# A change to a kernel

A Trainium2 kernel in Tile. Each change is traced through the code before it is run; then its result is given, and at the end why.

## The inputs

From the reference program:

~~~python
D_MODEL = 2048
BATCH = 1
SEQ = 128
DEPTH = 2
DEC_BATCH = 1
DEC_SEQ = 256
PAST_LEN = 128
GRID_W = 64
N_FNO_LAYERS = (DEPTH + 1) // 2
N_SSD_LAYERS = DEPTH // 2
FNO_WIDTH = 2 * D_MODEL
FNO_GROUPS = 16
FNO_GROUP_DIM = FNO_WIDTH // FNO_GROUPS
SSD_WIDTH = 2 * D_MODEL
SSD_HEAD_DIM = 64
SSD_HEADS = SSD_WIDTH // SSD_HEAD_DIM
SSD_GROUPS = 8
SSD_D_STATE = 128
SSD_CONV_W = 5
SSD_CONV_DIM = SSD_WIDTH + 2 * SSD_GROUPS * SSD_D_STATE
SSD_IN_DIM = SSD_WIDTH + SSD_CONV_DIM + 2 * SSD_HEADS
CHUNK = 128
DEEPNORM_ALPHA = (2 * DEPTH) ** 0.25
DEEPNORM_BETA = (8 * DEPTH) ** -0.25
LN_EPS = 1e-5
kernel_name = "fnet_ssd_hybrid_diffusion_step"
_drawn_inputs = setup_inputs
def setup_inputs(seed: int = 0) -> dict:
    key = jax.random.key(seed)
    ks = jax.random.split(key, 24)
    f32 = jnp.float32
    nrm = lambda k, s, sc: jax.random.normal(k, s, f32) * sc
    dt0 = jnp.exp(jax.random.uniform(ks[14], (N_SSD_LAYERS, 2, SSD_HEADS), f32,
                                     math.log(1e-3), math.log(1e-1)))
    return {
        "x_prompt": nrm(ks[0], (BATCH, SEQ, D_MODEL), 1.0),
        "x_sample": nrm(ks[1], (DEC_BATCH, DEC_SEQ, D_MODEL), 1.0),
        "state_ssd_ctx": nrm(ks[2], (DEC_BATCH, N_SSD_LAYERS, 2, SSD_HEADS, SSD_HEAD_DIM, SSD_D_STATE), 0.1),
        "c": nrm(ks[3], (DEC_BATCH, D_MODEL), 1.0),
        "c_ctx": nrm(ks[4], (D_MODEL,), 1.0),
        "w_ada": nrm(ks[5], (DEPTH, D_MODEL, 3 * D_MODEL), 0.5 * D_MODEL ** -0.5),
        "b_ada": nrm(ks[6], (DEPTH, 3 * D_MODEL), 0.02),
        "ln_g": 1.0 + nrm(ks[7], (DEPTH, D_MODEL), 0.02),
        "ln_b": nrm(ks[8], (DEPTH, D_MODEL), 0.02),
        "fno_w_in": nrm(ks[9], (N_FNO_LAYERS, D_MODEL, 2 * FNO_WIDTH), D_MODEL ** -0.5),
        "fno_w_out": nrm(ks[10], (N_FNO_LAYERS, FNO_WIDTH, D_MODEL), DEEPNORM_BETA * FNO_WIDTH ** -0.5),
        "ssd_w_in": nrm(ks[11], (N_SSD_LAYERS, D_MODEL, SSD_IN_DIM), D_MODEL ** -0.5),
        "ssd_conv_w": nrm(ks[12], (N_SSD_LAYERS, SSD_CONV_W, SSD_CONV_DIM), SSD_CONV_W ** -0.5),
        "ssd_conv_b": nrm(ks[13], (N_SSD_LAYERS, SSD_CONV_DIM), 0.02),
        "ssd_dt_bias": dt0 + jnp.log(-jnp.expm1(-dt0)),
        "ssd_a_log": jnp.log(jax.random.uniform(ks[15], (N_SSD_LAYERS, 2, SSD_HEADS), f32, 1.0, 16.0)),
        "ssd_d": 1.0 + nrm(ks[16], (N_SSD_LAYERS, SSD_HEADS), 0.1),
        "ssd_norm_w": 1.0 + nrm(ks[17], (N_SSD_LAYERS, SSD_WIDTH), 0.02),
        "ssd_w_out": nrm(ks[18], (N_SSD_LAYERS, SSD_WIDTH, D_MODEL), DEEPNORM_BETA * SSD_WIDTH ** -0.5),
    }
def setup_inputs(seed=0):
    import zlib
    import numpy as np
    out = dict(_drawn_inputs(seed))
    spreads = {}
    factors = {'state_ssd_ctx': 4.463, 'ssd_d': 8.0, 'ssd_norm_w': 8.0}
    for name, (base, spread) in spreads.items():
        noise = np.random.default_rng([zlib.crc32(name.encode()), seed]).standard_normal(out[name].shape)
        drawn = base * np.exp(spread * noise) if base else spread * noise
        out[name] = __import__('jax').numpy.asarray(drawn.astype(out[name].dtype))
    for name, factor in factors.items():
        out[name] = (out[name] * factor).astype(out[name].dtype)
    return out
~~~

## The kernel

This version passes the check below. Parts that the changes do not touch are left out, as marked.

~~~python
# ... lines 1 to 4 stand in the diff
from concourse import mybir
F32 = mybir.dt.float32
F32R = mybir.dt.float32r
AF = mybir.ActivationFunctionType
ALU = mybir.AluOpType
PSUM = bass.MemoryType.PSUM
DRAM = bass.MemoryType.DRAM
D = 2048
# ... lines 13 to 19 stand in the diff
NEG = -float(2.0 ** 100)
LTINY = 60.0 * math.log(2.0)
class Builder:
    def __init__(self, tc, a):
        self.tc, self.nc, self.a = tc, tc.nc, a
# ... lines 25 to 31 stand in the diff
        self.n += 1
        return f"{s}_{self.n}"
    def bank(self):
        return self.pps.tile([128, 512], F32, tag="ps", name=self.nm("ps"))
    def slot(self, pool, tag, dt=F32, shape=(128, T)):
        return pool.tile(list(shape), dt, tag=tag, name=self.nm(tag))
    def split(self, src, pool, tagh, tagl, n):
        nc = self.nc
        hi = pool.tile([128, n], F32R, tag=tagh, name=self.nm(tagh))
        lo = pool.tile([128, n], F32R, tag=tagl, name=self.nm(tagl))
        self.split_to(src, hi, lo)
        return hi, lo
    def split_to(self, src, hi, lo):
        self.nc.scalar.copy(hi, src)
        self.nc.vector.tensor_tensor(lo, src, hi.bitcast(F32), op=ALU.subtract)
    def unit(self, src):
        if self.pre:
# ... lines 49 to 59 stand in the diff
            next(self.adaq, None)
        return out
    def pop(self):
        if self.pend:
# ... lines 64 to 72 stand in the diff
        n = len(terms)
        for i, (lh, ll, rh, rl) in enumerate(terms):
            nc.tensor.matmul(out, lh, rh, start=start and i == 0, stop=False)
            nc.tensor.matmul(out, lh, rl, start=False, stop=False)
            nc.tensor.matmul(out, ll, rh, start=False, stop=stop and i == n - 1)
    def const(self, name, pool, shape, rounded=False):
        t = pool.tile(list(shape), F32, tag="c_" + name, name="c_" + name)
        self.nc.sync.dma_start(t, self.a[name])
        return t
    def run(self):
        tc = self.tc
        with tc.tile_pool(name="cst", bufs=1) as self.pc, tc.tile_pool(
            name="raw", bufs=4
        ) as self.praw, tc.tile_pool(name="hl", bufs=3) as self.phl, tc.tile_pool(
            name="hp", bufs=32
        ) as self.ph, tc.tile_pool(
            name="pps", bufs=8, space=PSUM
        ) as self.pps, tc.tile_pool(
            name="drm", bufs=1, space=DRAM
        ) as self.pd:
            self.setup()
            self.layer0()
            self.layer1()
    def setup(self):
        nc, pc, pd = self.nc, self.pc, self.pd
        self.ident = self.const("ident", pc, (128, 128))
# ... lines 99 to 103 left out
        self.cT = pc.tile([128, KT, 2], F32, tag="cT", name="cT")
        nc.sync.dma_start(self.cT, self.a["cT"])
        nc.scalar.activation(self.cT, self.cT, AF.Silu)
        self.mod = [pc.tile([128, KT, 4], F32, tag=f"mod{i}", name=f"mod{i}") for i in range(2)]
        self.xres = [pd.tile([128, D], F32, tag=f"xres{i}", name=f"xres{i}") for i in range(3)]
# ... lines 109 to 111 left out
    def newton_start(self, pool, var, n, tg="", eng=None):
        eng = eng or self.nc.vector
        v, y, q = (pool.tile([128, n], F32, tag=x + tg, name=self.nm(x)) for x in ("rv", "ry", "rq"))
        eng.tensor_scalar(v, var, EPS, None, op0=ALU.add)
        self.nc.scalar.activation(q, v, AF.Sqrt)
        return v, y, q, eng
    def newton_end(self, vyq):
# ... lines 119 to 122 left out
        eng.tensor_scalar(q, q, -0.5, 1.5, op0=ALU.mult, op1=ALU.add)
        eng.tensor_tensor(y, y, q, op=ALU.mult)
        return y
    def newton_rstd(self, pool, var, n, tg="", eng=None):
        return self.newton_end(self.newton_start(pool, var, n, tg, eng))
    def norm(self, pool, x, out):
# ... lines 129 to 137 left out
        for i in range(2):
            c = slice(1024 * i, 1024 * i + 1024)
            nc.scalar.activation(out[:, c], x[:, c], AF.Identity, bias=nb[:, 0:1], scale=rstd[:, 0:1])
    def to_hT(self, pool, xs, kts, mod, hT):
        nc = self.nc
        for kt in kts:
            ps = self.bank()
            for t in range(3):
                nc.tensor.transpose(ps[:, 128 * t : 128 * t + 128], xs[t][:, 128 * kt : 128 * kt + 128], self.ident)
            hm = pool.tile([128, T], F32, tag="hm", name=self.nm("hm"), bufs=3)
            nc.vector.tensor_scalar(hm[:, 0:128], ps[:, 0:128], mod[:, kt, 2:3], mod[:, kt, 0:1], op0=ALU.mult, op1=ALU.add)
            nc.scalar.activation(hm[:, 128:T], ps[:, 128:T], AF.Identity, bias=mod[:, kt, 1:2], scale=mod[:, kt, 3:4])
            hT[kt] = self.split(hm, self.ph, "h", "h", T)
    def arr1_unit(self, bank, t, lhs, unit, kt0, first, last):
        nc = self.nc
        wh, wl = unit
        c = slice(128 * t, 128 * t + 128)
        for i in range(2):
            rh, rl = wh[:, 512 * i : 512 * i + 512], wl[:, 512 * i : 512 * i + 512]
            lh, ll = lhs(kt0 + i)
            nc.tensor.matmul(bank, lh[:, c], rh, start=first and i == 0, stop=False)
            nc.tensor.matmul(bank, lh[:, c], rl, start=False, stop=False)
            nc.tensor.matmul(bank, ll[:, c], rh, start=False, stop=last and i == 1)
    def arr1_chunk(self, banks, lhs, src, nk, tail=0):
        held = []
        ts = sorted(banks) if isinstance(banks, dict) else range(3)
        for kp in range(nk):
            u = self.unit(src[kp])
            lhs(2 * kp), lhs(2 * kp + 1)
            if kp >= nk - tail:
                held.append((kp, u))
                continue
            for t in ts:
                self.arr1_unit(banks[t], t, lhs, u, 2 * kp, kp == 0, kp == nk - 1)
        for t in ts:
            for kp, u in held:
                self.arr1_unit(banks[t], t, lhs, u, 2 * kp, kp == 0, kp == nk - 1)
    def arr2_tile(self, src, hT):
        nc = self.nc
        ps = self.bank()
        o = ps[:, 0:T]
        for half in range(2):
            wh, wl = self.unit(src[half])
            if half == 1:
                self.pop()
            for i in range(8):
                kt = 8 * half + i
                c = slice(128 * i, 128 * i + 128)
                hh, hl = hT[kt]
                nc.tensor.matmul(o, wh[:, c], hh, start=kt == 0, stop=False)
                nc.tensor.matmul(o, wh[:, c], hl, start=False, stop=False)
                nc.tensor.matmul(o, wl[:, c], hh, start=False, stop=kt == KT - 1)
        return o
    def layer0(self):
# ... lines 192 to 251 stand in the diff
                ps2[:, 0:8].rearrange("p (k t c) -> p k t c", t=2, c=2),
                bada[:, 2 * e : 2 * e + 2, :].unsqueeze(3).to_broadcast([128, 2, 2, 2]),
                op=ALU.add,
            )
            nc.vector.tensor_scalar(mq[:, :, 2:4], mq[:, :, 2:4], 1.0, None, op0=ALU.add)
        def load_x(t):
            x = pool.tile([128, D], F32, tag=f"x{t}", name=f"x{t}")
            nc.sync.dma_start(x, a["xin"][t])
            if t:
                for s in range(4):
                    c = slice(512 * (s % 2), 512 * (s % 2) + 512)
                    ps = self.bank()
                    if s < 2:
                        nc.tensor.matmul(ps, ohr[:, 128 * t - 128 : 128 * t], posr[:, c], start=True, stop=True)
                    else:
                        nc.tensor.matmul(ps, ohc, posc[:, c], start=True, stop=True)
                    xc = x[:, 512 * s : 512 * s + 512]
                    nc.vector.tensor_tensor(xc, xc, ps, op=ALU.add)
            xn = pool.tile([128, D], F32, tag=f"xn{t}", name=f"xn{t}")
# ... lines 271 to 281 stand in the diff
            units = ada(e)
            for i in range(9):
                try:
                    next(units)
                except StopIteration as stop:
                    m8 = stop.value
                    break
                if e == 0 and i in (0, 2, 4):
                    raw_x.append(load_x(i // 2))
                if e and i == 0:
# ... lines 292 to 306 stand in the diff
        hi = pool.tile([128, n], F32R, tag=name + "h", name=name + "h")
        lo = pool.tile([128, n], F32R, tag=name + "l", name=name + "l")
# ... lines 309 to 315 stand in the diff
        ks1 = self.rconst("dfts1", pool, 512)
        ks = (ks0, ks1)
# ... lines 318 to 333 stand in the diff
                hi = pool.tile([128, 2, 2, 128], F32R, tag="eoh", name=self.nm("eoh"), bufs=3)
                lo = pool.tile([128, 2, 2, 128], F32R, tag="eol", name=self.nm("eol"), bufs=3)
                nc.scalar.copy(hi, f)
                nc.vector.tensor_tensor(lo, f, hi.bitcast(F32), op=ALU.subtract)
                eo.append((hi, lo))
            sz, EO = [], []
            for i in range(4):
                m = 4 * j + i
                if i == 2:
                    for gg in range(2):
                        EO.append(self.token_dft(pool, eo, gg, kp_, ks))
                zp = self.arr2_tile(a["wz"][m], hT)
                t = pool.tile([128, T], F32, tag="sz", name=self.nm("sz"), bufs=4)
                nc.scalar.activation(t, zp, AF.Silu)
                sz.append(t)
            for i in range(4):
                m = 4 * j + i
                (eh, el), (oh, ol) = EO[i // 2]
                py = self.bank()
                ce = slice(128 * (i % 2), 128 * (i % 2) + 128)
                co = slice(256 + 128 * (i % 2), 384 + 128 * (i % 2))
                self.mm3(
# ... lines 356 to 362 stand in the diff
        nc = self.nc
        A, B, C = self.bank(), self.bank(), self.bank()
        E = [(eo[t][0][:, 0, gg], eo[t][1][:, 0, gg]) for t in range(3)]
        O = [(eo[t][0][:, 1, gg], eo[t][1][:, 1, gg]) for t in range(3)]
        def seg(k, lo, hi):
            return k[0][:, lo:hi], k[1][:, lo:hi]
        self.mm3(A[:, 0:256], [E[0] + seg(kp_, 0, 256)])
        self.mm3(A[:, 256:512], [E[1] + seg(ks[0], 0, 256), E[2] + seg(ks[1], 0, 256)])
        self.mm3(B[:, 0:256], [O[0] + seg(kp_, 128, 384)])
        self.mm3(B[:, 256:512], [O[1] + seg(ks[0], 256, 512), O[2] + seg(ks[1], 256, 512)])
        self.mm3(C[:, 0:256], [O[1] + seg(ks[0], 0, 256), O[2] + seg(ks[1], 0, 256)])
        eh = pool.tile([128, T], F32R, tag="EO", name=self.nm("EO"), bufs=8)
        el = pool.tile([128, T], F32R, tag="EO", name=self.nm("EO"), bufs=8)
        nc.scalar.copy(eh, A[:, 128:512])
        nc.vector.tensor_tensor(el, A[:, 128:512], eh.bitcast(F32), op=ALU.subtract)
        of = pool.tile([128, T], F32, tag="of", name=self.nm("of"), bufs=1)
        nc.scalar.copy(of, B[:, 128:512])
        nc.vector.tensor_copy(of[0:1, 0:128], B[0:1, 0:128])
        nc.vector.tensor_copy(of[0:1, 128:T], C[0:1, 0:256])
        oh = pool.tile([128, T], F32R, tag="EO", name=self.nm("EO"), bufs=8)
        ol = pool.tile([128, T], F32R, tag="EO", name=self.nm("EO"), bufs=8)
        nc.scalar.copy(oh, of)
        nc.vector.tensor_tensor(ol, of, oh.bitcast(F32), op=ALU.subtract)
        return (eh, el), (oh, ol)
    def ada_stream(self, pool):
# ... lines 388 to 390 left out
        for v in range(4):
            for hf in range(2):
# ... lines 393 to 399 left out
                for kt in range(KT if vh < 7 else KT - GK):
                    w = pool.tile([128, 1024], F32, tag="rawa", name=self.nm("wada"), bufs=2)
                    nc.sync.dma_start(w, a["wada1"][vh, kt])
                    for c in range(2):
                        nc.vector.scalar_tensor_tensor(acc[c], w, self.cT[:, kt, c : c + 1], acc[c], op0=ALU.mult, op1=ALU.add)
                    if kt == KT - 1 and vh < 7:
                        for c in range(2):
                            hi, lo = self.split(acc[c], self.phl, "whi", "wlo", 1024)
                            for s in range(2):
                                row = pool.tile([1, 512], F32, tag="arow", name=self.nm("arow"))
                                ps = self.bank()
                                k = slice(512 * s, 512 * s + 512)
                                nc.tensor.matmul(ps, onesr, hi[:, k], start=True, stop=False)
                                nc.tensor.matmul(ps, onesr, lo[:, k], start=False, stop=True)
                                nc.scalar.copy(row, ps[0:1, :])
# ... lines 415 to 417 left out
    def mod1_cols(self, pool):
# ... lines 419 to 424 left out
        ps = self.bank()
        nc.tensor.transpose(ps[:, 0:64], rows, self.ident[0:64, 0:64])
        m = self.mod[1]
        nc.scalar.copy(m, ps[:, 0:64].rearrange("p (j k) -> p k j", j=4))
        nc.vector.tensor_scalar(m[:, :, 2:4], m[:, :, 2:4], 1.0, None, op0=ALU.add)
    def out_proj(self, pool, lhs, w, xres, layer, vgate, rms):
# ... lines 431 to 434 left out
        def load_gate(n):
            cs = slice(512 * n, 512 * n + 512)
            gate[n] = pool.tile([128, 2, 512], F32, tag="gb", name=self.nm("gb"), bufs=2)
            for c in range(2):
                nc.gpsimd.dma_start(gate[n][:, c, :], self.modrow[vgate][c : c + 1, cs].to_broadcast([128, 512]))
        def evac(n, t, bank):
            cs = slice(512 * n, 512 * n + 512)
            tm = pool.tile([128, 512], F32, tag="tm", name=self.nm("tm"), bufs=1)
            gt = gate[n][:, min(t, 1), :]
            if rms is None:
                nc.vector.tensor_tensor(tm, bank, gt, op=ALU.mult)
            else:
                nc.vector.scalar_tensor_tensor(tm, bank, rs[:, t : t + 1], gt, op0=ALU.mult, op1=ALU.mult)
            nc.vector.tensor_tensor(r[t][:, cs], r[t][:, cs], tm, op=ALU.add)
            nc.vector.bn_stats(st[t][:, n, :], r[t][:, cs])
        for n in range(2):
            load_gate(n)
            banks = [self.bank() for _ in range(3)]
            self.arr1_chunk(banks, lhs, w[n], 16)
            if n == 0:
                for t in range(3):
                    nc.sync.dma_start(r[t], xres[t])
                    nc.vector.tensor_scalar(r[t], r[t], ALPHA, None, op0=ALU.mult)
                rs = rms() if rms is not None else None
            for t in range(3):
                evac(n, t, banks[t])
        load_gate(2)
        banks = [self.bank() for _ in range(3)]
        first = self.bank()
        for kp in range(16):
            u = self.unit(w[2][kp])
            for t in range(3):
                self.arr1_unit(banks[t], t, lhs, u, 2 * kp, kp == 0, kp == 15)
            self.arr1_unit(first, 0, lhs, self.unit(w[3][kp]), 2 * kp, kp == 0, kp == 15)
        load_gate(3)
        for _ in self.adaq:
# ... lines 471 to 473 left out
        for k, (row, hf) in enumerate([(0, 0), (1, 0), (0, 1), (1, 1)]):
            p, tg, nb = (self.pa, "rawa", 2) if layer == 0 and k > 1 else (pool, f"gain{k}", 1)
            t = p.tile([128, 1024], F32, tag=tg, name=self.nm("gain"), bufs=nb)
# ... lines 477 to 479 left out
        for t in range(3):
            evac(2, t, banks[t])
        evac(3, 0, first)
        xn = {0: self.post_norm(pool, r[0], st[0], gain, 0, layer)}
        banks = {t: self.bank() for t in (1, 2)}
        self.arr1_chunk(banks, lhs, w[3], 16, 3)
        if layer == 0:
            return self.close0(pool, evac, banks, r, st, gain, xn)
        for t in (1, 2):
            evac(3, t, banks[t])
            self.post_norm(pool, r[t], st[t], gain, t, layer)
    def close0(self, pool, evac, banks, r, st, gain, xn):
        tc, nc = self.tc, self.nc
        halves = [slice(1024 * i, 1024 * i + 1024) for i in range(2)]
        hm, mv, nt, rstd = {}, {}, {}, {}
        st2 = {t: pool.tile([128, 4, 6], F32, tag=f"st2{t}", name=self.nm("st2")) for t in (1, 2)}
        def start(t):
            evac(3, t, banks[t])
# ... lines 498 to 500 left out
        def scale(t, hf):
            x = r[t][:, halves[hf]]
            nc.vector.scalar_tensor_tensor(x, x, mv[t][:, 0:1], gain[0, hf], op0=ALU.subtract, op1=ALU.mult)
        def shift(t, hf):
            x = r[t][:, halves[hf]]
            nc.vector.scalar_tensor_tensor(x, x, rstd[t][:, 0:1], gain[1, hf], op0=ALU.mult, op1=ALU.add)
        def junk():
            return pool.tile([128, 1024], F32, tag="gb", name=self.nm("junk"), bufs=2)
# ... lines 509 to 511 left out
        with tc.manual_schedule(engines={mybir.EngineType.DVE, mybir.EngineType.Activation, mybir.EngineType.Pool}):
# ... lines 513 to 523 left out
            nc.gpsimd.tensor_scalar(mean, s1[:, 0, 0:1], s1[:, 0, 1:2], -1.0 / D, op0=ALU.add, op1=ALU.mult)
# ... lines 525 to 531 left out
            nc.gpsimd.tensor_scalar(var, s1[:, 2, 0:1], s1[:, 2, 1:2], 1.0 / D, op0=ALU.add, op1=ALU.mult)
# ... lines 533 to 539 left out
            x1 = [self.pa.tile([128, 1024], F32, tag="rawa", name=self.nm("xn"), bufs=2) for _ in range(2)]
# ... lines 541 to 552 left out
            pre = [self.unit(self.a["wi"][0][0])]
# ... lines 554 to 557 left out
            nc.vector.tensor_scalar(x2[1], r[2][:, halves[1]], mv2[:, 0:1], y2[:, 0:1], op0=ALU.subtract, op1=ALU.mult)
# ... lines 559 to 562 left out
            hi = {}
            for kt in range(KT + 1):
                if kt == 5:
                    pre.append(self.unit(self.a["wi"][0][1]))
                if kt < KT - 5:
                    t2.send(1)
                if kt < KT:
                    hi[kt] = self.slot(self.ph, "h", F32R)
                    nc.scalar.copy(hi[kt], hm[kt])
                if kt:
                    lo = self.slot(self.ph, "h", F32R)
                    nc.vector.tensor_tensor(lo, hm[kt - 1], hi[kt - 1].bitcast(F32), op=ALU.subtract)
                    self.hT[kt - 1] = hi[kt - 1], lo
# ... lines 576 to 579 left out
    def hm_tile(self, t, xn, hm):
        nc, mod = self.nc, self.mod[1]
        c = slice(128 * t, 128 * t + 128)
        s, b = (2, 0) if t == 0 else (3, 1)
        ps4 = []
        for k4 in range(4):
            ps4.append(self.bank())
# ... lines 587 to 590 left out
        for kt in range(KT):
            if t == 0:
                hm[kt] = self.pg.tile([128, T], F32, tag="g", name=self.nm("hm"))
            q = 128 * (kt % 4)
            p = ps4[kt // 4][:, q : q + 128]
            if t and kt // 4 % 2 == 0:
                nc.vector.tensor_scalar(hm[kt][:, c], p, mod[:, kt, s : s + 1], mod[:, kt, b : b + 1], op0=ALU.mult, op1=ALU.add)
# ... lines 598 to 602 left out
    def last_gate(self, pool):
        nc, a = self.nc, self.a
        ps = self.bank()
        rows = [slice(32 * s, 32 * s + 2) for s in range(2)]
        for kt in range(KT - GK, KT):
            p, tg = (self.praw, "raw") if kt < KT - GK + 4 else (self.phl, ("whi", "wlo")[kt % 2])
            w = p.tile([128, 1024], F32, tag=tg, name=self.nm("wg"))
            nc.sync.dma_start(w, a["wada1"][7, kt])
            for s in range(2):
                nc.tensor.matmul(ps[rows[s], :], self.cT[:, kt, :], w[:, 512 * s : 512 * s + 512], start=kt == KT - GK, stop=False)
        for c in range(2):
            for s in range(2):
                nc.tensor.matmul(ps[rows[s], :], self.pick[:, 1 - c : 3 - c], self.gacc[c][:, 512 * s : 512 * s + 512], start=False, stop=c == 1)
        def evac():
            b = pool.tile([34, 512], F32, tag="tm", name="grow", bufs=1)
            for s in range(2):
                nc.scalar.copy(b[rows[s], :], ps[rows[s], :])
                nc.sync.dma_start(self.modrow[3][:, 1024 + 512 * s : 1536 + 512 * s], b[rows[s], :])
        return evac
    def post_norm(self, pool, r, st, gain, t, layer):
# ... lines 623 to 627 left out
        for hf in range(2):
            c = slice(1024 * hf, 1024 * hf + 1024)
            x = r[:, c]
            nc.vector.scalar_tensor_tensor(x, x, mv[:, 0:1], gain[0, hf], op0=ALU.subtract, op1=ALU.mult)
            nc.vector.scalar_tensor_tensor(x, x, rstd[:, 0:1], gain[1, hf], op0=ALU.mult, op1=ALU.add)
            if layer == 1:
                nc.sync.dma_start(a["y"][t][:, c], x)
            elif t == 2:
# ... lines 636 to 638 left out
                junk = pool.tile([128, 1024], F32, tag="gb", name=self.nm("junk"), bufs=2)
# ... lines 640 to 643 left out
        halves = [slice(1024 * i, 1024 * i + 1024) for i in range(2)]
        out = [r[:, c] for c in halves]
        if t:
            tgs, nb = (("rawa", "rawa"), 2) if t == 1 else (("acc0", "acc1"), 1)
            out = [self.pa.tile([128, 1024], F32, tag=tg, name=self.nm("xn"), bufs=nb) for tg in tgs]
        if t == 2:
# ... lines 650 to 655 left out
            nc.vector.tensor_scalar(out[1], r[:, halves[1]], mv[:, 0:1], rstd[:, 0:1], op0=ALU.subtract, op1=ALU.mult)
            return out
        mean, var, sq = st2[:, 1, 0:1], st2[:, 1, 1:2], st2[:, 2, 0:2]
        nc.gpsimd.tensor_scalar(mean, st2[:, 0, 0:1], st2[:, 0, 1:2], -1.0 / D, op0=ALU.add, op1=ALU.mult)
        for hf in range(2):
            junk = pool.tile([128, 1024], F32, tag="gb", name=self.nm("junk"), bufs=2)
            nc.scalar.activation(junk, r[:, 1024 * hf : 1024 * hf + 1024], AF.Square, bias=mean, accum_out=sq[:, hf : hf + 1])
        nc.gpsimd.tensor_scalar(var, sq[:, 0:1], sq[:, 1:2], 1.0 / D, op0=ALU.add, op1=ALU.mult)
# ... lines 664 to 669 left out
    def layer1(self):
        tc, nc, a = self.tc, self.nc, self.a
        with tc.tile_pool(name="sqp", bufs=1, side="right", reuse_waits="tile") as psq:
            sqa = psq.tile([128, T], F32, tag="sqa", name="sqa")
            nc.gpsimd.memset(sqa, 0.0)
            nw = self.const("nw", psq, (128, 32))
            with tc.tile_pool(name="l1", bufs=1, reuse_waits="tile") as pool:
                self.ssd(pool, sqa)
            with tc.tile_pool(name="l1o", bufs=1, reuse_waits="tile") as pool:
                ghl = {}
                def lhs(i):
                    if i in ghl:
                        return ghl[i]
                    gr = self.praw.tile([128, 1024], F32, tag="raw", name=self.nm("gr"))[:, 0:T]
                    nc.sync.dma_start(gr, self.gbuf[i])
                    if i < 16:
                        hi, lo = self.slot(self.ph, "h", F32R), self.slot(self.ph, "h", F32R)
                    else:
                        hi = pool.tile([128, T], F32R, tag="ghl", name=self.nm("ghl"), bufs=32)
                        lo = pool.tile([128, T], F32R, tag="ghl", name=self.nm("ghl"), bufs=32)
                    nc.scalar.activation(hi, gr, AF.Copy, scale=nw[:, i : i + 1])
                    nc.vector.scalar_tensor_tensor(lo, gr, nw[:, i : i + 1], hi.bitcast(F32), op0=ALU.mult, op1=ALU.subtract)
                    ghl[i] = (hi, lo)
                    return ghl[i]
                def rms():
                    ps = self.bank()
                    for t in range(3):
                        nc.tensor.matmul(ps[:, 2 * t : 2 * t + 2], sqa[:, 128 * t : 128 * t + 128], self.ones, start=True, stop=True)
                    v = pool.tile([128, 3], F32, tag="rmsv", name="rmsv")
                    nc.vector.tensor_scalar(v, ps[:, 0:6].rearrange("p (t c) -> p t c", c=2)[:, :, 0], 1.0 / W, None, op0=ALU.mult)
                    return self.newton_rstd(pool, v, 3)
                self.out_proj(pool, lhs, a["wo1"], self.x1res, 1, 3, rms)
    def dt_stage(self, pool, tp):
        nc, a, hT = self.nc, self.a, self.hT
        dtb = self.const("dtb", pool, (128, 2))
# ... lines 705 to 709 left out
        nc.scalar.copy(win, wraw)
# ... lines 711 to 714 left out
        ps = self.arr2_tile(a["wi"][0], hT)
        xd, p, q, e, dt = (tmp(x) for x in ("xd", "p", "q", "e", "dt"))
        nc.scalar.activation(xd, ps, AF.Identity, bias=dtb[:, 0:1])
        av = tp.tile([128, 1], F32, tag="av", name="av")
        def softplus0():
# ... lines 720 to 724 left out
            nc.vector.tensor_scalar(p, e, 2.0, None, op0=ALU.add)
            nc.vector.reciprocal(q, p)
        def softplus1():
# ... lines 728 to 730 left out
            for k in (15, 13, 11):
                nc.vector.scalar_tensor_tensor(p, p, 1.0 / k, q, op0=ALU.add, op1=ALU.mult)
        def softplus2():
            for k in (9, 7, 5, 3):
                nc.vector.scalar_tensor_tensor(p, p, 1.0 / k, q, op0=ALU.add, op1=ALU.mult)
            nc.vector.tensor_scalar(e, e, 2.0, None, op0=ALU.mult)
            nc.vector.scalar_tensor_tensor(p, p, 1.0, e, op0=ALU.add, op1=ALU.mult)
            nc.vector.scalar_tensor_tensor(dt, xd, 0.0, p, op0=ALU.max, op1=ALU.add)
            nc.vector.tensor_scalar(e, dt, av[:, 0:1], None, op0=ALU.mult)
        def log_dt():
            nc.vector.tensor_scalar(q, dt, float(2.0 ** -60), None, op0=ALU.max)
            nc.scalar.activation(q, q, AF.Ln)
            nc.vector.tensor_scalar(xd, xd, LTINY, 0.0, op0=ALU.add, op1=ALU.min)
            nc.vector.tensor_tensor(q, q, xd, op=ALU.add)
# ... lines 745 to 750 left out
    def dt_rest(self, pool, tp, st, tmp, trif, win, dt, q, e):
        nc = self.nc
        pt = self.bank()
# ... lines 754 to 756 left out
        nc.scalar.copy(daT, pt[:, 0:T])
        yield
        pa = self.bank()
        c0, c1, c2 = slice(0, 128), slice(128, 256), slice(256, 384)
        F, B = slice(0, 64), slice(64, 128)
        tf, on, tb = trif[:, 0, :], trif[:, 1, :], trif[:, 2, :]
# ... lines 763 to 774 left out
        nc.scalar.copy(acs, pa[:, 0:T])
        v = tmp("v")
        nc.vector.tensor_tensor(v, q, acs, op=ALU.subtract)
# ... lines 778 to 784 left out
        for x, hi, lo in ((acs, ah, al), (v, vh, vl)):
            nc.scalar.copy(hi, x)
            nc.vector.tensor_tensor(lo, x, hi.bitcast(F32), op=ALU.subtract)
        yield
        pw = self.bank()
        nc.tensor.transpose(pw[:, 0:128], ws, self.ident)
        wtok = pool.tile([128, 128], F32, tag="wtok", name="wtok")
        nc.scalar.copy(wtok, pw[:, 0:128])
        bias = self.const("kbias", pool, (128, 2))
        R, L = {}, {}
        st.update(wtok=wtok, R=R, L=L)
        for d in range(2):
            if d == 1:
                yield
            for qd in range(2):
                w4 = win[:, 2 * d + qd, :]
                for (dst, hi, lo, j0, bc, tg) in ((R, ah, al, 0, 0, "R"), (L, vh, vl, 16, 1, "L")):
                    pr = self.bank()
                    nc.tensor.matmul(pr[:, 0:T], w4[:, 24 - j0 : 152 - j0], hi, start=True, stop=False)
                    nc.tensor.matmul(pr[:, 0:T], w4[:, 16 - j0 : 144 - j0], lo, start=False, stop=True)
                    t = pool.tile([128, T], F32R, tag=f"{tg}{d}{qd}", name=f"{tg}{d}{qd}")
                    nc.scalar.activation(t, pr[:, 0:T], AF.Identity, bias=bias[:, bc : bc + 1])
                    dst[d, qd] = t
    def ssd(self, pool, sqa):
        tc, nc, a, hT = self.tc, self.nc, self.a, self.hT
        with tc.tile_pool(name="ssdw", bufs=1, side="right", reuse_waits="tile") as wp:
            st = self.dt_stage(pool, wp)
            self.groups(pool, wp, sqa, st)
    def groups(self, pool, wp, sqa, st):
        nc, a, hT = self.nc, self.a, self.hT
        ind = self.const("ind", pool, (128, 6))
        masks = [self.const("maskf", pool, (128, 128)), self.const("maskb", pool, (128, 128))]
# ... lines 817 to 819 left out
        nc.scalar.copy(sel, kr)
        cw = self.const("convw", pool, (128, 48, 6))
        dsk = self.const("dsk", pool, (128, 32))
# ... lines 823 to 849 left out
        for g in range(8):
# ... lines 851 to 853 left out
            for i in range(6):
                ps = self.arr2_tile(a["wi"][1 + 10 * g + i], hT)
                cb = cbuf[ci % NB]
                ci += 1
                nc.scalar.copy(cb[:, 2:130], ps[:, 0:128])
                nc.scalar.copy(cb[:, 132:388], ps[:, 128:T])
# ... lines 860 to 862 left out
                for k in (0, 1, 3, 4):
                    nc.vector.scalar_tensor_tensor(acc, cb[:, k : k + 386], w[:, k : k + 1], acc, op0=ALU.mult, op1=ALU.add)
                nc.scalar.activation(xbc[:, i, 0:128], acc[:, 0:128], AF.Silu)
                nc.scalar.activation(xbc[:, i, 128:T], acc[:, 130:386], AF.Silu)
                self.pop()
# ... lines 868 to 871 left out
            for i in range(4):
                ps = self.arr2_tile(a["wi"][7 + 10 * g + i], hT)
                nc.scalar.copy(zs[:, i, :], ps)
                if i == 3:
                    nc.scalar.activation(zs, zs, AF.Silu)
                self.pop()
        while pend:
            self.pop()
    def ssd_pieces(self, pool, wp, g, xbc, zs, s0, Kx, dts, masks, sel, dsk, sqa):
        nc, a = self.nc, self.a
        q, gi = g // 4, g % 4
        rows = slice(32 * gi, 32 * gi + 32)
        st = {}
        def prep0():
            Bt, Ct = xbc[:, 4, :], xbc[:, 5, :]
            p1, p2 = self.bank(), self.bank()
# ... lines 888 to 892 left out
            nc.scalar.copy(cbt[:, 0:2, :], p2[:, 0:256])
            nc.scalar.copy(cbt[:, 2:6, :], p1)
            st["cb"] = cbt
            st["xt"] = wp.tile([128, 4, 3, 128], F32, tag="xt", name=self.nm("xt"), bufs=1)
        def prep1(i0):
            def f():
                for i in (i0, i0 + 1):
                    p = self.bank()
                    for t in range(3):
                        nc.tensor.transpose(p[:, 128 * t : 128 * t + 128], xbc[:, i, 128 * t : 128 * t + 128], self.ident)
                    nc.scalar.copy(st["xt"][:, i], p[:, 0:T])
            return f
        blocks = [(0, 0, (0, 1), 0), (1, 1, (0, 1), 2), (1, 2, (0,), 3), (2, 1, (1,), 4), (2, 2, (0, 1), 5)]
        def expo(hh, bi):
            def f():
                ms = st.setdefault(("m", hh), {})
                for (sc, lc, dirs, cbi) in blocks[bi : bi + 1]:
                    es = []
                    for d in dirs:
                        p = self.bank()
# ... lines 913 to 921 left out
                        if sc == lc:
                            nc.vector.tensor_tensor(
# ... lines 924 to 926 left out
                                op=ALU.add,
# ... lines 928 to 933 left out
                    if len(es) == 2:
                        nc.gpsimd.tensor_tensor(es[0], es[0], es[1], op=ALU.add)
# ... lines 936 to 943 left out
        def ypiece(hp):
            def f():
                ms, xt = st["m", hp // 2], st["xt"]
                R = dts["R"]
                py = self.bank()
# ... lines 949 to 958 left out
                po, pe = self.bank(), self.bank()
                for d in range(2):
                    k = slice(256 * d, 256 * d + 256)
# ... lines 962 to 968 left out
                nc.vector.scalar_tensor_tensor(y, xbc[:, hp, :], dsk[:, ct : ct + 1], py[:, 0:T], op0=ALU.mult, op1=ALU.add)
                nc.gpsimd.tensor_tensor(ee[:, 0], ee[:, 0], ee[:, 1], op=ALU.add)
                nc.vector.tensor_tensor(y[:, 128:T], y[:, 128:T], ee[:, 0], op=ALU.add)
# ... lines 972 to 974 left out
                nc.gpsimd.tensor_tensor(sqa, sqa, sq, op=ALU.add)
                nc.gpsimd.dma_start(self.gbuf[ct], y)
            return f
        def states(d):
            def f():
# ... lines 980 to 987 left out
                p = self.bank()
# ... lines 989 to 997 left out
                nc.scalar.copy(so, p)
# ... lines 999 to 1001 left out
        return (
            [prep0, prep1(0), prep1(2)]
            + ex[0]
            + [ex[1][0], ypiece(0), ypiece(1)]
            + ex[1][1:]
            + [states(0), ypiece(2), ypiece(3), states(1)]
        )
def _pos_parts():
    f = np.float32
    dim = D // 2
    omega = (f(1.0) / (f(10000.0) ** (np.arange(dim // 2, dtype=f) / f(dim / 2)))).astype(f)
    def sc(pos):
        ang = pos.astype(f)[:, None] * omega[None, :]
        return np.concatenate([np.sin(ang), np.cos(ang)], axis=-1).astype(f)
    return sc(np.arange(4)), sc(np.arange(64))
def _shape_constants():
    f = np.float32
    c = {}
    c["posr"], c["posc"] = _pos_parts()
    tk = np.arange(256)
# ... lines 1022 to 1032 stand in the diff
        th = 2.0 * np.pi * ((i[:, None] * i[None, :]) % n) / n
        return np.cos(th) / np.sqrt(n), np.sin(th) / np.sqrt(n)
    cp, sp = dft(128)
    c["dftp"] = np.concatenate([sp, cp, sp], 1).astype(f)
    cs, ss = dft(256)
    both = np.concatenate([cs, ss], 1).astype(f)
    c["dfts0"], c["dfts1"] = both[:128].copy(), both[128:].copy()
    alt = np.where(np.arange(256) % 2 == 0, 1.0, -1.0)
    ce, co = cs[:128].copy(), -ss[:128]
    ce[0] = (1.0 + alt) / 32.0
    co[0] = (1.0 - alt) / 32.0
    c["dftc"] = np.concatenate([ce, co], 1).astype(f)
    i = np.arange(128)
    le = (i[:, None] <= i[None, :]).astype(f)
    c["tri"] = np.stack([le, np.ones((128, 128), f), le.T], 1)
    c["maskf"] = np.where(i[:, None] <= i[None, :], 0.0, NEG).astype(f)
    c["maskb"] = np.where(i[:, None] >= i[None, :], 0.0, NEG).astype(f)
    win = np.zeros((128, 4, 152), f)
    for d in range(2):
        for q in range(2):
            for gi in range(4):
# ... lines 1054 to 1056 left out
    kb = np.zeros((128, 2), f)
# ... lines 1058 to 1060 left out
    ind = np.zeros((128, 6), f)
# ... lines 1062 to 1064 left out
    sel = np.zeros((128, 4, 2, 64), f)
# ... lines 1066 to 1071 left out
def layout(x_prompt, x_sample, state_ssd_ctx, c, c_ctx, w_ada, b_ada, ln_g, ln_b, fno_w_in,
# ... lines 1073 to 1077 left out
    o["cT"] = cc(np.stack([c_ctx, c[0]], -1).reshape(KT, 128, 2).transpose(1, 0, 2))
    w = w_ada[0][:, : 2 * D].reshape(4, 4, 128, 2, 8, 256)
    o["wada0"] = cc(w.transpose(4, 3, 0, 2, 1, 5)).reshape(8, 2, 4, 128, 1024)
    o["badaT"] = cc(b_ada[0][: 2 * D].reshape(2, KT, 128).transpose(2, 1, 0))
    vs = [(0, 2), (1, 0), (1, 1), (1, 2)]
    o["wada1"] = cc(np.stack([w_ada[l][:, v * D : v * D + D].reshape(KT, 128, 2, 1024).transpose(2, 0, 1, 3) for l, v in vs])).reshape(8, KT, 128, 1024)
    o["bada1"] = cc(np.stack([b_ada[l][v * D : v * D + D] for l, v in vs])).reshape(8, 1024)
    o["ln"] = cc(np.stack([ln_g[0], ln_b[0], ln_g[1], ln_b[1]]))
# ... lines 1086 to 1094 left out
    o["wu"] = arr1(wi[:, :W][:, cols], 8)
# ... lines 1096 to 1100 left out
    order = [np.arange(dc, dc + 128)]
    for g in range(8):
        order += [xc + 512 * g + np.arange(512), bc + 128 * g + np.arange(128), cn + 128 * g + np.arange(128), zc + 512 * g + np.arange(512)]
    o["wi"] = arr2(wi[:, np.concatenate(order)])
    cw = np.concatenate([ssd_conv_w[0], ssd_conv_b[0][None]], 0)
    order = []
    for g in range(8):
        order += [512 * g + np.arange(512), W + 128 * g + np.arange(128), W + 1024 + 128 * g + np.arange(128)]
    o["convw"] = cc(cw[:, np.concatenate(order)].reshape(6, 48, 128).transpose(2, 1, 0))
    o["dtb"] = cc(np.stack([ssd_dt_bias[0].reshape(128), ssd_a_log[0].reshape(128)], -1))
# ... lines 1111 to 1117 left out
def kernel(**inputs):
    import concourse.bacc as bacc
    from concourse.bass_utils import run_bass_kernel_spmd
# ... lines 1121 to 1136 left out
~~~

## The check

Each version is built for the chip and then run in the instruction-level simulator with its race detector on. The run must end, and the outputs must be finite and agree with the reference within bounds. A version can fail by a data race, a semaphore race, a deadlock, NaN or inf, wrong values, a read of memory that it has not written, or a refusal by the build. The simulator fills memory that was never written with NaN and refuses most reads of bytes that still belong to an earlier tile. Tile gives a tile its slot at its first write; tiles of one tag take their slots in the order in which the code first writes them, while other ready work may be reordered; a deadlock over slots is found when the kernel is built. The race detector takes semaphore waits and drains, with what follows from them, as order. Queue order serves between TensorE's matmuls and transposes, except in the row-tile case below; on another engine it does not order a compute instruction's write after an earlier compute instruction's read, whatever the distance. It also counts as data races, when nothing orders them, two engines on one PSUM bank and 32-partition quadrant, reads included; two matmuls from different row tiles of one tiling mode into one bank and quadrant; and two Pool instructions in which different Q7 cores both read or both write the same 16 partitions, the cores being counted from each operand's start partition. A wait on an engine's compute instruction covers its earlier compute instructions. Most reads of SBUF or PSUM bytes last written under another tensor's name are refused, padding included.

## Change 1, to the kernel above

~~~diff
--- before.py
+++ after.py
@@ -1,4 +1,5 @@
 import math
+from contextlib import ExitStack
 import numpy as np
 import concourse.bass as bass
 import concourse.tile as tile
@@ -13,7 +14,9 @@
 KT = 16
 W = 4096
 GK = 8
-HX = 3
+XR = 4
+UJ = 4
+RF, RW = 0.9, 0.6
 T = 384
 ALPHA = 4.0 ** 0.25
 EPS = 1e-5
@@ -25,7 +28,7 @@
         self.n = 0
         self.rate = self.debt = 0.0
         self.adaq = iter(())
-        self.xraw, self.alt = None, False
+        self.xraw, self.alt = None, 3
         self.pend = []
         self.pre = []
     def nm(self, s):
@@ -49,11 +52,7 @@
             return self.pre.pop(0)
         raw = self.rawt("raw")
         self.nc.sync.dma_start(raw, src)
-        if self.xraw is not None and self.alt:
-            out = [self.xraw.tile([128, 1024], F32R, tag=tg, name=self.nm(tg), bufs=HX) for tg in ("xwhi", "xwlo")]
-            self.split_to(raw, *out)
-        else:
-            out = self.split(raw, self.phl, "whi", "wlo", 1024)
+        out = self.split(raw, self.phl, "whi", "wlo", 1024)
         self.debt += self.rate
         while self.debt >= 1.0:
             self.debt -= 1.0
@@ -64,9 +63,9 @@
             self.pend.pop(0)()
     def rawt(self, nm):
         if self.xraw is not None:
-            self.alt = not self.alt
-            if self.alt:
-                return self.xraw.tile([128, 1024], F32, tag="xraw", name=self.nm(nm), bufs=4)
+            self.alt = (self.alt + 1) % (XR + 4)
+            if self.alt >= 4:
+                return self.xraw.tile([128, 1024], F32, tag="xraw", name=self.nm(nm), bufs=XR)
         return self.praw.tile([128, 1024], F32, tag="raw", name=self.nm(nm))
     def mm3(self, out, terms, start=True, stop=True):
         nc = self.nc
@@ -192,60 +191,77 @@
         tc, nc, a = self.tc, self.nc, self.a
         hT = [None] * KT
         self.hT = hT
+        stack = ExitStack()
+        self.pu = pu = stack.enter_context(tc.tile_pool(name="up", bufs=UJ, side="right", reuse_waits="tile"))
         with tc.tile_pool(name="head", bufs=1, reuse_waits="tile") as pool:
             self.xraw = pool
-            u01 = self.head(pool, hT)
+            u = self.head(pool, hT)
             self.xraw = None
-        with tc.tile_pool(name="gp", bufs=34, side="right", reuse_waits="tile") as pg:
+        with stack, tc.tile_pool(name="gp", bufs=18, side="right", reuse_waits="tile") as pg:
             self.pg = pg
             with tc.tile_pool(name="ada", bufs=1, reuse_waits="tile") as pa:
                 self.pa = pa
                 self.adaq = self.ada_stream(pa)
                 with tc.tile_pool(name="l0a", bufs=1, reuse_waits="tile") as pool:
-                    self.rate = 0.85
-                    g = self.fnet(pool, pg, hT, u01)
+                    self.rate = RF
+                    g = self.fnet(pool, pg, hT, u)
                 with tc.tile_pool(name="l0b", bufs=1, reuse_waits="tile") as pool:
-                    ghl = {}
+                    ghl, four = {}, []
                     def lhs(i):
                         if i not in ghl:
-                            p, tg = (self.ph, "h") if i < 16 else (pg, "g")
-                            ghl[i] = self.split(g[i], p, tg, tg, T)
+                            if i < 16:
+                                hi, lo = (self.slot(self.ph, "h", F32R) for _ in range(2))
+                            elif i == 31:
+                                hi, lo = (self.slot(pool, f"gx{k}", F32R) for k in range(2))
+                            elif i < 24 or i == 30:
+                                hi, lo = (self.slot(pg, "g", F32R) for _ in range(2))
+                            else:
+                                if not four:
+                                    u = pu.tile([128, 4, T], F32R, tag="u", name=self.nm("ghl4"))
+                                    four.extend(u[:, k, :] for k in range(4))
+                                hi, lo = four.pop(0), four.pop(0)
+                            self.split_to(g[i], hi, lo)
+                            ghl[i] = hi, lo
                         return ghl[i]
-                    self.rate = 0.6
+                    self.rate = RW
                     self.out_proj(pool, lhs, a["wo0"], [a["xin"][0]] + self.xres[1:], 0, 0, None)
                     self.rate = 0.0
     def head(self, pool, hT):
         tc, nc, a = self.tc, self.nc, self.a
-        silP = pool.tile([128, KT, 132], F32R, tag="silP", name="silP")
-        nc.vector.memset(silP.bitcast(F32), 0.0)
-        nc.scalar.copy(silP[:, :, 4:6], self.cT)
-        nc.vector.tensor_tensor(silP[:, :, 6:8], self.cT, silP.bitcast(F32)[:, :, 4:6], op=ALU.subtract)
+        sil = pool.tile([128, KT, 32], F32, tag="sil", name="sil")
+        nc.vector.memset(sil, 0.0)
+        nc.vector.tensor_copy(sil[:, :, 0:2], self.cT)
         bada = self.const("badaT", pool, (128, KT, 2))
-        comb = self.const("comb", pool, (8, 4))
+        comb = self.const("comb", pool, (128, 2))
         posr = self.const("posr", pool, (4, 1024))
         posc = self.const("posc", pool, (64, 1024))
         ohr = self.const("ohr", pool, (4, 256))
         ohc = self.const("ohc", pool, (64, 128))
         xs = []
         def ada(e):
-            ps = self.bank()[:, 0:256]
+            ps = self.bank()
             for typ in range(2):
                 for un in range(4):
-                    wh, wl = self.unit(a["wada0"][e, typ, un])
+                    w = self.rawt("wada")
+                    nc.sync.dma_start(w, a["wada0"][e, typ, un])
                     for i in range(4):
-                        kt = 4 * un + i
-                        lh = silP[:, kt, 4 - 4 * typ : 132 - 4 * typ]
-                        c = slice(256 * i, 256 * i + 256)
-                        nc.tensor.matmul(ps, lh, wh[:, c], start=typ == 0 and kt == 0, stop=False)
-                        nc.tensor.matmul(ps, lh, wl[:, c], start=False, stop=typ == 1 and kt == KT - 1)
+                        nc.tensor.matmul(
+                            ps[32 * i : 32 * i + 32, 256 * typ : 256 * typ + 256],
+                            sil[:, 4 * un + i, :],
+                            w[:, 256 * i : 256 * i + 256],
+                            start=un == 0,
+                            stop=un == 3,
+                        )
                     yield
-            m8 = pool.tile([8, 256], F32, tag="m8", name=self.nm("m8"), bufs=2)
-            nc.scalar.copy(m8, ps[0:8, :])
+            m8 = pool.tile([128, 512], F32, tag="m8", name=self.nm("m8"), bufs=2)
+            nc.scalar.copy(m8, ps)
             return m8
         def columns(e, m8):
             ps2 = self.bank()
             for i in range(2):
-                nc.tensor.matmul(ps2[:, 4 * i : 4 * i + 4], m8[:, 128 * i : 128 * i + 128], comb, start=True, stop=True)
+                for typ in range(2):
+                    o, k = 4 * i + 2 * typ, 256 * typ + 128 * i
+                    nc.tensor.matmul(ps2[:, o : o + 2], m8[:, k : k + 128], comb, start=True, stop=True)
             mq = self.mod[0][:, 2 * e : 2 * e + 2, :]
             nc.vector.tensor_tensor(
                 mq.rearrange("p k (t c) -> p k t c", t=2),
@@ -271,11 +287,27 @@
             self.norm(pool, x, xn)
             xs.append(xn)
             return x
-        banks = [[self.bank() for _ in range(3)] for _ in range(2)]
-        def useg(e, j):
-            u = self.unit(a["wu"][j, e])
+        U = [self.pu.tile([128, 3, 512], F32, tag="u", name=self.nm("u")) for _ in range(UJ)]
+        held = {}
+        def useg(j, k, last):
+            if j not in held:
+                held[j] = [self.bank() for _ in range(3)], k
+            banks, k0 = held[j]
+            u = self.unit(a["wu"][j, k])
             for t in range(3):
-                self.arr1_unit(banks[j][t], t, lambda kt: hT[kt], u, 2 * e, e == 0, e == 7)
+                self.arr1_unit(banks[t], t, lambda kt: hT[kt], u, 2 * k, k == k0, last)
+            if last:
+                del held[j]
+                for t in range(3):
+                    if k0 == 0:
+                        nc.scalar.copy(U[j][:, t, :], banks[t])
+                    else:
+                        nc.vector.tensor_tensor(U[j][:, t, :], banks[t], U[j][:, t, :], op=ALU.add)
+        order = []
+        for k in range(0, 8, 2):
+            order += [(0, k, False), (1, k, False), (0, k + 1, True), (1, k + 1, True)]
+            for j in range(2, UJ):
+                order += [(j, k, False), (j, k + 1, True)]
         raw_x = []
         m8 = None
         for e in range(8):
@@ -292,15 +324,15 @@
                     columns(e - 1, m8)
                 if e and i == 1:
                     self.to_hT(pool, xs, range(2 * e - 2, 2 * e), self.mod[0], hT)
-                if e and i % 4 == 3:
-                    useg(e - 1, i // 4)
-            if e in (3, 4):
-                nc.gpsimd.dma_start(self.xres[e - 2], raw_x[e - 2])
+                if e and i in (2, 4, 5, 7) and order[0][1] < e:
+                    useg(*order.pop(0))
         columns(7, m8)
         self.to_hT(pool, xs, range(14, 16), self.mod[0], hT)
-        for j in range(2):
-            useg(7, j)
-        return banks
+        while order:
+            useg(*order.pop(0))
+        for t in (1, 2):
+            nc.gpsimd.dma_start(self.xres[t], raw_x[t])
+        return U
     def rconst(self, name, pool, n):
         t = self.praw.tile([128, 1024], F32, tag="raw", name=self.nm("dftraw"))[:, 0:n]
         self.nc.sync.dma_start(t, self.a[name])
@@ -309,7 +341,7 @@
         self.nc.scalar.copy(hi, t)
         self.nc.vector.tensor_tensor(lo, t, hi.bitcast(F32), op=ALU.subtract)
         return hi, lo
-    def fnet(self, pool, pg, hT, u01):
+    def fnet(self, pool, pg, hT, U):
         nc, a = self.nc, self.a
         kp_ = self.rconst("dftp", pool, 384)
         ks0 = self.rconst("dfts0", pool, 512)
@@ -318,16 +350,16 @@
         kc = self.rconst("dftc", pool, 512)
         g = [None] * 32
         for j in range(8):
-            if j < 2:
-                banks = u01[j]
-            else:
+            if j >= UJ:
                 banks = [self.bank() for _ in range(3)]
                 self.arr1_chunk(banks, lambda kt: hT[kt], a["wu"][j], 8)
             eo = []
             for t in range(3):
-                pv = banks[t].rearrange("p (g h d) -> p g h d", g=2, h=2)
-                u2 = pool.tile([128, 2, 128], F32, tag="of", name=self.nm("u2"), bufs=1)
-                nc.scalar.copy(u2, pv[:, :, 1, :])
+                pv = (U[j][:, t, :] if j < UJ else banks[t]).rearrange("p (g h d) -> p g h d", g=2, h=2)
+                u2 = pv[:, :, 1, :]
+                if j >= UJ:
+                    u2 = pool.tile([128, 2, 128], F32, tag="of", name=self.nm("u2"), bufs=1)
+                    nc.scalar.copy(u2, pv[:, :, 1, :])
                 f = pool.tile([128, 2, 2, 128], F32, tag="eof", name=self.nm("eof"), bufs=1)
                 nc.vector.tensor_tensor(f[:, 0], pv[:, :, 0, :], u2, op=ALU.add)
                 nc.vector.tensor_tensor(f[:, 1], pv[:, :, 0, :], u2, op=ALU.subtract)
@@ -356,7 +388,12 @@
                     py[:, 0:T],
                     [(kc[0][:, ce], kc[1][:, ce], eh, el), (kc[0][:, co], kc[1][:, co], oh, ol)],
                 )
-                g[m] = pg.tile([128, T], F32, tag="g", name=self.nm("g"))
+                if m < 16:
+                    g[m] = self.slot(pg, "g")
+                else:
+                    if i == 0:
+                        g4 = self.pu.tile([128, 4, T], F32, tag="u", name=self.nm("g4"))
+                    g[m] = g4[:, i, :]
                 nc.vector.tensor_tensor(g[m], py[:, 0:T], sz[i], op=ALU.mult)
         return g
     def token_dft(self, pool, eo, gg, kp_, ks):
@@ -1022,11 +1059,9 @@
     c["ohr"] = (np.arange(4)[:, None] == tk[None, :] // 64).astype(f)
     c["ohc"] = (np.arange(64)[:, None] == tk[None, :128] % 64).astype(f)
     c["ident"] = np.eye(128, dtype=f)
-    comb = np.zeros((8, 4), f)
-    for typ in range(2):
-        for cond in range(2):
-            comb[4 * typ + cond, 2 * typ + cond] = 1.0
-            comb[4 * typ + 2 + cond, 2 * typ + cond] = 1.0
+    comb = np.zeros((128, 2), f)
+    for cond in range(2):
+        comb[cond::32, cond] = 1.0
     c["comb"] = comb
     def dft(n):
         i = np.arange(n)
~~~

### Trace

1. Hunks in order.
- Import of `ExitStack`; `HX` goes; `XR`, `UJ`, `RF`, `RW` arrive.
- `self.alt` becomes a counter. `unit` always splits into `whi`/`wlo`. `rawt` alternates 4 `xraw` with 4 `raw`.
- `layer0`: new right-side pool `up` (tag `u`, 4 slots), `gp` cut from 34 to 18, and `lhs` spreads its splits over `h`, `g`, `u`, `gx0`, `gx1`.
- `head`: `sil` [128,16,32] replaces `silP`; `ada` becomes fp32 column-tiled matmuls; `m8` is [128,512]; `comb` is [128,2].
- `useg` now accumulates pairs of k into SBUF tiles `U`; the xres DMAs move to the end.
- `fnet`: j < 4 reads `U`; g[16..31] live in `g4` tiles of tag `u`.
- `_shape_constants`: `comb`.

2. `rawt`. alt starts at 3, so the sequence is 4,5,6,7 (xraw), then 0,1,2,3 (raw). Both tags have 4 buffers. `xraw` is None after `head`, so later calls take `raw`. `HX` has no remaining printed use.

3. `ada` values. `w[:, 256*i : ...]` holds rows kt = 4·un+i, because `wada0` is laid out as (e, typ, un, p, i, col). The stationary `sil[:, 4*un+i, :]` has columns 0,1 = cT and columns 2..31 zero, set by the memset. So quadrant i receives the sum over un for kt = 4·un+i, in rows 32i and 32i+1. `comb[cond::32, cond] = 1.0` picks 32i+cond for the four i, which restores the sum over all 16 kt. In `columns`, o = 4i+2·typ and k = 256·typ+128·i; the reader splits `(k t c)` with k=i, t=typ, c=cond. Indices agree.

4. Does `start` in `ada` spoil a neighbour? typ=0 in quadrant i starts at un=0 and stops at un=3. typ=1, un=0 then clears the written bits of the whole bank in that quadrant, including typ 0's columns. The Trainium skill's PSUM page says first_mm clears bits and not data, and typ 0 adds nothing afterwards. typ=1, un=1..3 find their own 256 columns' bits set. Quadrants i are cleared independently, since the output is 32 partitions. Are they row tiles of one bank? K is 128 in every one, so they differ only in column tile and write disjoint quadrants. Column starts 0/32/64/96 with 32 columns are allowed. After 32 matmuls all 128×512 elements are written, so `copy(m8, ps)` reads nothing unwritten.

5. Operands: `sil`, `w`, `m8`, `comb` are all F32, so no F32/F32R mixture. N is 256 or 2. `U` add has one PSUM input and one SBUF input. The `fnet` sums for j < 4 have two SBUF inputs, both starting at partition 0: no quadrant mismatch. `sil` is written by Vector twice, memset then copy, tracked by Tile.

6. `useg` order. Per pair: (0,k),(1,k),(0,k+1,last),(1,k+1,last),(2,k),(2,k+1,last),(3,k),(3,k+1,last); 32 entries.
- e=1: (0,0),(1,0); then (0,1) fails 1<1.
- e=2: (0,1)L,(1,1)L,(2,0),(2,1)L.
- e=3: (3,0),(3,1)L,(0,2),(1,2).
- e=7: (3,4),(3,5)L,(0,6),(1,6). The remaining six run after the loop.

Is hT present? An entry with k ≤ e−1 needs kt up to 2e−1; `to_hT` at e, i=1 makes 2e−2 and 2e−1, and the first useg of e is at i=2. For k=7, `to_hT(14,16)` precedes the tail. Closed.

7. Accumulation. `held[j]` records k0; `first` is k == k0 and `last` is the second k; then `del held[j]`. At k0 = 0, `scalar.copy` fills U; at 2, 4, 6 Vector adds into it. Four pairs give all 8 units. U[j] is written before its first read.

8. Banks. At most 6 are held (j=0 and 1 open together), plus one for `ada`, leaving one for `columns` and `to_hT`, each of which is evacuated without waiting on a later bank. `m8` of e−1 is copied at the StopIteration before ada(e). At e=0 no useg bank exists while `load_x` runs. No cycle over the 8 slots.

9. Tag `u`. U[0..3] fill the four slots. `g4` is taken at j=4,5,6,7, i=0, and its slot belongs to U[0..3], last read at j=0..3. In `l0b`, indices 24..29 take 12 halves = 3 tiles. Tile one (i=24) takes the slot of g[16..19], already split; tile two (i=26) that of g[20..23]; tile three (i=28) that of g[24..27], whose last split is i=27. g[28..31] are never displaced. Can i=28 block on itself? No: 27 comes before it.

10. Tag `g`, 18 slots. g[0..15] use 16. lhs(0..15) goes to `h`, freeing them. lhs(16) has two spare slots in any case. 16..23 and 30 make 9×2 = 18 halves. Then `hm_tile` asks for 16 more in `close0`. Under a ring those are the slots of ghl 16..23, used by kp 8..11. With `tail=3` only kp 13..15 are postponed, so the 16 slots are released by matmuls already traced before `close0`. ghl 30 need not be freed for hm. This was the likeliest deadlock and it closes by count. `gx0`/`gx1` are allocated once.

11. Space. Right side: 18·1536 + 4·6144 = 52224 bytes, equal to the old 34·1536. Head: silP 8448 and xwhi/xwlo 24576 go, sil 2048 and 2048 more of m8 come; with `up` at 24576 the sum falls by 4352. `l0b` grows by 3072: printed tiles r 24576, gb 8192, tm 2048, two gains 8192 and gx make 46080 plus small ones. `l0a`, in the same place, is 49664 (constants 15360, eof 2048, eoh/eol 12288, EO 12288, of 1536, sz 6144). Hidden lines of l0b cannot be summed, but the margin against l0a is about 3.5 KiB.

12. Pool nesting. `up` opens first on the right, `gp` above it; `with stack, gp` closes gp first. LIFO holds. `head` on the left closes before `gp` opens.

13. xres DMAs after the tail: x tiles have bufs=1, one writer per tag, never overwritten after `load_x`; the reads in `out_proj` come through DRAM tiles tracked by Tile. Rate: fnet now has 4·8+64 = 96 units, ×0.9 ≈ 86 steps, beyond the about 32 that the first gate row needs before `load_gate(0)`.

14. Names: inside `lhs`, `u` is local and `pool` resolves to the l0b pool when called. `hi` as a slice of `u` gives [128,384] and serves `lh[:, c]` and `bitcast`.

15. Weighing: no fault found. The riskiest new access is hm and the ghl halves sharing 18 `g` slots, closed by `i < 24 or i == 30` against `tail=3`. Residual risk lies in hidden l0b tiles and in the builder's view of the column-tiled fp32 matmuls. A pass is forecast.

Verdict before the run: it passes the check (chance of passing: 83 in 100).

### Result

The version passed the check.

## Why change 1 passed

A near version deadlocked:

~~~text
DeadlockException: Deadlock detected!
Tile gb_1295_7187 (needed by I-7188, InstDMACopy from kernel.py::474) is waiting for a slot of tag 'gb' of pool 'l0b' (bufs=2); all of that tag's slots are held by gb_1090_6113, gb_1224_6723.
Tile ghl4_1218_6680 (needed by I-6681, InstTensorCopy from kernel.py::48) is waiting for a slot of tag 'u' of pool 'up' (bufs=4); all of that tag's slots are held by g4_1080_6077, ghl4_1192_6553, ghl4_1197_6586, ghl4_1201_6615.
Tile acc_1326_7300 (needed by I-7302, InstMemset from kernel.py::431) is waiting for a slot of tag 'acc0' of pool 'ada' (bufs=1); all of that tag's slots are held by acc_1231_6735.
[cut]
~~~

From that version to this one:

~~~diff
--- before.py
+++ after.py
@@ -17,5 +17,5 @@
 XR = 4
 UJ = 4
-RF, RW = 0.7, 0.85
+RF, RW = 0.9, 0.6
 T = 384
 ALPHA = 4.0 ** 0.25
@@ -212,5 +212,7 @@
                             if i < 16:
                                 hi, lo = (self.slot(self.ph, "h", F32R) for _ in range(2))
-                            elif i < 24 or i == 31:
+                            elif i == 31:
+                                hi, lo = (self.slot(pool, f"gx{k}", F32R) for k in range(2))
+                            elif i < 24 or i == 30:
                                 hi, lo = (self.slot(pg, "g", F32R) for _ in range(2))
                             else:
~~~

Tag `u` has four slots, and a slot frees only after its tile's last reader. After `fnet` they hold g[16..19], g[20..23], g[24..27] and g[28..31], one `g4` tile of four slices in each slot.

In the passing version `elif i < 24 or i == 30` and the `gx` branch leave i = 24..29 for `u`: 12 halves, three tiles. They are first written at i = 24, 26 and 28, after the splits of i = 19, 23 and 27. The tile of g[28..31] is never displaced.

The near version used `elif i < 24 or i == 31`, so i = 24..30 went to `u`: 14 halves, a fourth tile first written at i = 30. Its copy reads g[30], which lies in the only remaining old tile, and g[31] is read later still. That is the message: `ghl4_1218_6680` waits while `g4_1080_6077` and three `ghl4` tiles hold all four slots. The copy needs a slot that it must itself finish reading. The `gb` and `acc0` lines are likely waiters behind it; the message is cut.

The deciding rule, a tag's slots being freed by last accessors, comes from the message and the code. The near build gives no program.

The trace in hindsight. The forecast was right. Step 9 decided it: three tiles for 24..29, with "g[28..31] are never displaced". Steps 10 and 15 ranked tag `g` as the riskiest, but the near deadlock was over `u`; the `g` count of 18 halves is the same in both versions.

False: step 13, "one writer per tag". `load_x` writes x by a DMA and, for t = 1 and 2, by four Vector adds.

Step 11's `l0b` total and step 13's "about 32" steps rested on left-out lines. The pass settles the fit, the fp32 column-tiled matmuls in the simulator and the `hm` slots; chip behaviour is not run.

To carry over. When one tag's slots are reused for a new tile while old tiles in it are still being consumed, find the index at which each new tile is first written and check that the displaced tile's last read comes strictly before it, or can run without waiting for that write or for work behind it, the new tile's own source included.
